# A change to a kernel

A Trainium2 kernel in Tile. Each change is traced through the code before it is run; then its result is given, and at the end why.

## The inputs

From the reference program:

~~~python
D_MODEL = 2048
BATCH = 1
SEQ = 256
DEPTH = 1
CONV_WIDTH = 4
CHUNK = 64
N_BRANCH = 3
BRANCH_WIDTH = D_MODEL // 2
LRU_WIDTH = BRANCH_WIDTH
LRU_BLOCKS = 16
LRU_BLOCK_DIM = LRU_WIDTH // LRU_BLOCKS
LRU_C = 8.0
GLA_HEADS = 4
GLA_DK = D_MODEL // 16
GLA_DV = BRANCH_WIDTH // GLA_HEADS
GLA_LOWRANK = 16
GLA_TAU = 16.0
DN_HEADS = 8
DN_DK = D_MODEL // 16
DN_DV = BRANCH_WIDTH // DN_HEADS
D_FF = 4 * D_MODEL
DEEPNORM_ALPHA = (2.0 * DEPTH) ** 0.25
DEEPNORM_BETA = (8.0 * DEPTH) ** -0.25
LN_EPS = 1e-5
NORM_EPS = 1e-6
IN_SPLITS = (
    LRU_WIDTH,
    LRU_WIDTH,
    GLA_HEADS * GLA_DK,
    GLA_HEADS * GLA_DK,
    GLA_HEADS * GLA_DV,
    GLA_LOWRANK,
    GLA_HEADS * GLA_DV,
    DN_HEADS * (2 * DN_DK + DN_DV),
    DN_HEADS,
    DN_HEADS,
    DN_HEADS * DN_DV,
    N_BRANCH * D_MODEL,
)
D_IN = sum(IN_SPLITS)
kernel_name = 'hybrid_rglru_gla_gdn_deepnorm'
_first_inputs = setup_inputs
_narrow_inputs = setup_inputs
~~~

## The kernel

This version passes the check below. Parts that the changes do not touch are left out, as marked.

~~~python
from contextlib import ExitStack
import concourse.bass as bass
import concourse.tile as tile
from concourse import mybir
from concourse._compat import with_exitstack
F32 = mybir.dt.float32
F32R = mybir.dt.float32r
U32 = mybir.dt.uint32
AF = mybir.ActivationFunctionType
ALU = mybir.AluOpType
P = 128
D = 2048
T = 256
KT = D // P
NT = T // P
FF = 4 * D
W = D // 2
ALPHA = 2.0 ** 0.25
LN_EPS = 1e-5
NORM_EPS = 1e-6
GELU_C = 0.7978845608028654
C_LRU_W = 0
C_LRU_B = C_LRU_W + 32
C_LRU_BA = C_LRU_B + 8
C_LRU_BI = C_LRU_BA + 8
C_DN_W = C_LRU_BI + 8
C_BA2 = C_DN_W + 96
C_GLA_G = C_BA2 + 4
C_DN_G = C_GLA_G + 2
# ... lines 30 to 32 left out
C_DTB = C_BB1 + 16
C_SGN = C_DTB + 1
NPAR = C_SGN + 1
K_ID = 0
K_U = 128
K_SL = 256
K_GM = 384
K_M1 = 512
K_M2 = 640
K_ONE = 768
K_SCAN = 896
NCON = K_SCAN + 256
L_LAM = 0
L_ALOG = 8
NLAT = 9
R_ALR = 0
R_B = 32
R_A = 64
@with_exitstack
def trunk_kernel(ctx, tc, xw, xtok, par, lat, con, wab, wa2, wB, wV, wR, wZ, wG, wBr, wO, w1, w2a, w2b, rows, bg, out):
    nc = tc.nc
    ve, sc, te, gp = nc.vector, nc.scalar, nc.tensor, nc.gpsimd
    const = ctx.enter_context(tc.tile_pool(name="const", bufs=1))
    big = ctx.enter_context(tc.tile_pool(name="big", bufs=1))
    wp = ctx.enter_context(tc.tile_pool(name="wp", bufs=3))
    b4 = ctx.enter_context(tc.tile_pool(name="b4", bufs=23))
    sm = ctx.enter_context(tc.tile_pool(name="sm", bufs=3))
    ps = ctx.enter_context(tc.tile_pool(name="ps", bufs=4, space=bass.MemoryType.PSUM))
    dr = ctx.enter_context(tc.tile_pool(name="dr", bufs=2, space=bass.MemoryType.DRAM))
    def mm_tile(name):
        return ps.tile([P, 512], F32, tag="mm", name=name)
    def mx_tile(name):
        return ps.tile([P, 512], F32, tag="mx", name=name)
    def b4_tile(name, shape, dt=F32):
        return b4.tile(shape, dt, tag="b4", name=name)
    def t2_tile(name, shape, dt=F32):
        return sm.tile(shape, dt, tag="t2", name=name, bufs=8)
    def t1_tile(name, shape, dt=F32):
        return sm.tile(shape, dt, tag="t1", name=name, bufs=7)
    def split(raw, hi, lo):
        i1 = sc.copy(hi, raw)
        i2 = ve.tensor_tensor(lo, raw, hi.bitcast(F32), ALU.subtract)
        return i1, i2
    def pairs(name):
        t = [big.tile([P, 8, 2, T], F32R, tag="xx", name=f"{name}{i}", bufs=2) for i in range(2)]
        return t, [v[:, :, 0, :] for v in t], [v[:, :, 1, :] for v in t]
    xx, xh, xl = pairs("xx")
    class Job:
        def __init__(self, src, nk, mm, evac):
            self.src, self.nk, self.mm, self.evac = src, nk, mm, evac
    def load(job):
        job.raw = wp.tile([P, job.nk, P], F32, tag="raw", name="raw")
        nc.sync.dma_start(job.raw, job.src)
    def prep(job, keep=False):
        job.hi, job.lo = [], []
        for a in range(0, job.nk, 8):
            if keep:
                hi, lo = b4_tile("hik", [P, 8, P], F32R), b4_tile("lok", [P, 8, P], F32R)
            else:
                hi = wp.tile([P, 8, P], F32R, tag="hi", name="hi")
                lo = wp.tile([P, 8, P], F32R, tag="lo", name="lo")
            split(job.raw[:, a:a + 8, :], hi, lo)
            job.hi.append(hi)
            job.lo.append(lo)
    def flat(v):
        return v.rearrange("p a t -> p (a t)")
    def mmB(acc, job, r, part, start, stop):
        hi, lo = job.hi[part], job.lo[part]
        for k in range(8):
            te.matmul(acc, lhsT=hi[:, k, :], rhs=flat(r[:, k]), start=start and k == 0, stop=False)
        for k in range(8):
            te.matmul(acc[:, :T], lhsT=lo[:, k, :], rhs=r[:, k, 0, :], start=False, stop=stop and k == 7)
    def both(acc, dst=None):
        s = dst if dst is not None else t1_tile("sum", [P, T])
        sc.copy(s, acc[:, T:])
        ve.tensor_tensor(s, acc[:, :T], s, ALU.add)
        return s
    def jobB(src, evac, r=None):
        r = r or xx
        job = Job(src, 8 * len(r), None, None)
        def mm():
            acc = mm_tile("accB")
            n = len(r)
            for i in range(n):
                mmB(acc, job, r[i], i, i == 0, i == n - 1)
            evac(acc)
        job.mm = mm
        return job
    live = []
    def pump(dve, act):
        for gen in list(live):
            while dve > 0 and act > 0:
                try:
                    c = next(gen)
                except StopIteration:
                    live.remove(gen)
                    break
                if c is None:
                    break
                dve -= c[0]
                act -= c[1]
    def finish():
        while live:
            pump(1e9, 1e9)
# ... lines 137 to 145 left out
    pt = const.tile([P, NPAR], F32, name="pt")
# ... lines 147 to 161 left out
    ct = const.tile([P, NCON], F32, name="ct")
    lt = const.tile([P, NLAT], F32, name="lt")
    wa2_sb = const.tile([16, 512], F32, name="wa2_sb")
    wab_sb = [b4_tile(f"wab{i}", [P, 8, P]) for i in range(2)]
    def load_consts():
        nc.sync.dma_start(ct, con)
        nc.sync.dma_start(lt, lat)
        nc.sync.dma_start(wa2_sb, wa2)
        ve.tensor_copy(SLr, SL)
        ve.tensor_copy(ONEr, ONE)
    def load_wab():
        for i in range(2):
            nc.sync.dma_start(wab_sb[i], wab[:, 8 * i:8 * i + 8, :])
    ident = ct[:, K_ID:K_ID + P]
    U = ct[:, K_U:K_U + P]
    SL = ct[:, K_SL:K_SL + P]
    GM = ct[:, K_GM:K_GM + P].bitcast(U32)
    M1 = ct[:, K_M1:K_M1 + P]
    M2 = ct[:, K_M2:K_M2 + P]
    ONE = ct[:, K_ONE:K_ONE + P]
    SCAN = ct[:, K_SCAN:K_SCAN + 256]
    def col(c):
        return pt[:, c:c + 1]
    SLr = const.tile([P, P], F32R, name="SLr")
    ONEr = const.tile([P, P], F32R, name="ONEr")
    eps = const.tile([P, 4], F32, name="eps")
    gp.memset(eps[:, 0:1], 4 * NORM_EPS)
    gp.memset(eps[:, 1:2], NORM_EPS)
    gp.memset(eps[:, 2:3], 512 * NORM_EPS)
    gp.memset(eps[:, 3:4], LN_EPS)
    g4 = const.tile([P, 3], F32, name="g4")
    ve.tensor_scalar(g4, pt[:, C_GLA_G:C_GLA_G + 3], 0.25, None, ALU.mult)
    zs = const.tile([P, T], F32, name="zs")
    gtok = const.tile([P, NT, 8], F32, name="gtok")
    btok = const.tile([P, NT, 8], F32, name="btok")
    egr0 = const.tile([P, 8], F32, name="egr0")
    egc1 = const.tile([P, 8], F32, name="egc1")
    negc1 = const.tile([P, 8], F32, name="negc1")
    sp8 = const.tile([P, 8], F32, name="sp8")
    gk = []
    def evac_small(acc):
        ve.tensor_scalar(zs, both(acc), col(C_DTB), col(C_SGN), ALU.add, ALU.mult)
        live.append(gen_small())
    def gen_small():
        zg = b4_tile("zg", [P, 4, T])
        ge = b4_tile("ge", [P, 4, T])
        gu = b4_tile("gu", [P, 4, T])
        gr = b4_tile("gr", [P, 4, T])
        yield None
        for hp in range(2):
# ... lines 212 to 216 left out
            for j in range(2):
                h = 2 * hp + j
                ve.tensor_scalar(zg[:, h, :], p[:, j * T:(j + 1) * T], col(C_BA2 + h), None, ALU.add)
        lz = t1_tile("lz", [P, T])
        le = t1_tile("le", [P, T])
        lu = t1_tile("lu", [P, T])
        lr = t1_tile("lr", [P, T])
        lw = sm.tile([P, 5, 8], F32, tag="lw", name="lw", bufs=1)
        ve.tensor_copy(lz, zs)
        ve.tensor_copy(lw[:, 0, :], lt[:, L_LAM:L_LAM + 8])
        sets = [(zg, ge, gu, gr), (lz, le, lu, lr), (lw[:, 0, :], lw[:, 1, :], lw[:, 2, :], lw[:, 3, :])]
        for z, e, u, r in sets:
            ve.scalar_tensor_tensor(e, z, -1.0, z, ALU.mult, ALU.max)
        for z, e, u, r in sets:
            sc.activation(e, e, AF.Exp, scale=-1.0)
        acol = sm.tile([P, 1], F32, tag="acol", name="acol", bufs=1)
        sc.activation(acol, lt[:, L_ALOG:L_ALOG + 1], AF.Exp)
        ve.tensor_copy(lw[:, 4, :], lw[:, 1, :])
        for z, e, u, r in sets:
            ve.tensor_scalar(u, e, 1.0, None, ALU.add)
            ve.scalar_tensor_tensor(e, u, 1.0, e, ALU.subtract, ALU.subtract)
        yield (2, 1)
        for z, e, u, r in sets:
            sc.activation(u, u, AF.Ln)
        for z, e, u, r in sets:
            sc.activation(r, u, AF.Exp, scale=-1.0)
        yield (0, 2)
        for z, e, u, r in sets[::-1]:
            ve.tensor_tensor(e, e, r, ALU.mult)
            ve.tensor_tensor(u, u, e, ALU.subtract)
            if z is not zg and z is not lz:
                ve.tensor_tensor(u, u, lw[:, 4, :], ALU.min)
            ve.scalar_tensor_tensor(z, z, 0.0, u, ALU.min, ALU.subtract)
            yield (1.5, 0)
        ve.tensor_scalar(sp8, lw[:, 0, :], 8.0, None, ALU.mult)
        gk.append(zg)
        wt = lr
        sc.activation(wt, lz, AF.Exp)
        ve.tensor_scalar(wt[R_A:R_A + 32, :], lz[R_A:R_A + 32, :], acol[R_A:R_A + 32, :], None, ALU.mult)
        yield None
        p = mx_tile("p_bg")
        for tt in range(NT):
            te.transpose(p[:, tt * P:(tt + 1) * P], wt[:, tt * P:(tt + 1) * P], ident)
        pv = p[:, :T].rearrange("p (t c) -> p t c", c=P)
        ve.tensor_copy(btok, pv[:, :, R_B:R_B + 8])
        ve.tensor_copy(gtok, pv[:, :, R_A:R_A + 8])
# ... lines 263 to 266 left out
        te.matmul(p2[:, 8:16], lhsT=U, rhs=gtok[:, 1, :], start=True, stop=True)
        sc.activation(egr0, p2[:, 0:8], AF.Exp)
        sc.activation(egc1, p2[:, 8:16], AF.Exp)
        ve.tensor_scalar(negc1, egc1, -1.0, None, ALU.mult)
        yield (1.5, 1.5)
        for h in range(4):
            ve.tensor_tensor_scan(ge[:, h, :], SCAN, zg[:, h, :], 0.0, ALU.mult, ALU.add)
        yield (1.6, 0)
        sc.activation(gu, ge, AF.Exp, scale=1.0 / 16)
        sc.activation(gr, ge, AF.Exp, scale=-1.0 / 16)
        gev = ge.rearrange("p h (c t) -> p (h c) t", t=64)
        zgv = zg.rearrange("p h (c t) -> p (h c) t", t=64)
        ve.tensor_tensor(zgv, gev[:, :, 63:64].to_broadcast([P, 16, 64]), gev, ALU.subtract)
        sc.activation(zg, zg, AF.Exp, scale=1.0 / 16)
        gla["eb"], gla["enb"], gla["ekd"] = gu, gr, zg
        yield (1.2, 3)
    def to_branch(src, hi, lo):
        sc.copy(hi, src)
        ve.tensor_tensor(lo, src, hi.bitcast(F32), ALU.subtract)
    def to_branch_scaled(src, g, hi, lo):
        sc.activation(hi, src, AF.Copy, scale=g)
        ve.scalar_tensor_tensor(lo, src, g, hi.bitcast(F32), ALU.mult, ALU.subtract)
    yh = {}
    yl = {}
    def y_alloc(b):
        yh[b] = [b4_tile(f"yh{b}_{i}", [P, 4, T], F32R) for i in range(2)]
        yl[b] = [b4_tile(f"yl{b}_{i}", [P, 4, T], F32R) for i in range(2)]
    lru = {}
    def conv(acc, dst, c0, bias=None):
        if bias is None:
            sc.activation(dst, acc, AF.Copy, scale=col(c0 + 3))
        else:
            sc.activation(dst, acc, AF.Identity, scale=col(c0 + 3), bias=bias)
        for s in range(1, 4):
            ve.scalar_tensor_tensor(dst[:, s:], acc[:, :T - s], col(c0 + 3 - s), dst[:, s:], ALU.mult, ALU.add)
    def evac_lru_x(k):
        def f(acc):
            if k % 4 == 0:
                lru["xc", k // 4] = b4_tile("xc", [P, 4, T])
            conv(both(acc), lru["xc", k // 4][:, k % 4, :], C_LRU_W + 4 * k, col(C_LRU_B + k))
        return f
    def evac_lru_y(k):
        def f(acc):
            if k % 4 == 0:
                lru["y", k // 4] = b4_tile("yb", [P, 4, T])
            both(acc, lru["y", k // 4][:, k % 4, :])
            if k % 4 == 3:
                live.append(gen_lru(k // 4))
        return f
    def gen_lru(hf):
        xc, yb = lru["xc", hf], lru["y", hf]
        R = b4_tile("lruR", [P, 4, T])
        I = b4_tile("lruI", [P, 4, T])
        A = b4_tile("lruA", [P, 4, T])
        H = b4_tile("lruH", [P, 4, T])
# ... lines 322 to 335 left out
        sc.activation(H, H, AF.Tanh, scale=GELU_C)
# ... lines 337 to 347 left out
        sc.activation(R, R, AF.Sqrt, scale=-1.0)
# ... lines 349 to 362 left out
    def evac_gla_q(h):
        def f(acc):
            if h == 0:
                gla["qe"] = b4_tile("qe", [P, 4, T])
            ve.scalar_tensor_tensor(gla["qe"][:, h, :], both(acc), P ** -0.5, gla["eb"][:, h, :], ALU.mult, ALU.mult)
        return f
    def evac_gla_k(h):
        def f(acc):
            if h == 0:
                gla["ke"] = b4_tile("ke", [P, 4, T])
                gla["kd"] = b4_tile("kd", [P, 4, T])
            acc = both(acc)
            ve.tensor_tensor(gla["ke"][:, h, :], acc, gla["enb"][:, h, :], ALU.mult)
            ve.tensor_tensor(gla["kd"][:, h, :], acc, gla["ekd"][:, h, :], ALU.mult)
        return f
    def silu2(acc, dst, use_act=True):
        t = t1_tile("th", [P, T])
        sc.activation(t, acc, AF.Tanh, scale=0.5)
        ve.scalar_tensor_tensor(dst, t, 1.0, acc, ALU.add, ALU.mult)
    def jobs_tok(src, nkg, rows_of, evac, nm):
        accs = []
        jobs = []
        for kg in range(nkg):
            job = Job(src[kg], 16, None, None)
            def mm(job=job, kg=kg):
                if kg == 0:
                    accs.extend(mm_tile(nm) for _ in range(NT))
                for k4 in range(4):
                    k = 4 * kg + k4
                    hi = job.hi[k4 // 2].rearrange("p k c -> p (k c)")[:, (k4 % 2) * 512:(k4 % 2) * 512 + 512]
                    lo = job.lo[k4 // 2].rearrange("p k c -> p (k c)")[:, (k4 % 2) * 512:(k4 % 2) * 512 + 512]
                    rh, rl = rows_of(k)
                    for tt in range(NT):
                        sh, sl = rh[:, tt * P:(tt + 1) * P], rl[:, tt * P:(tt + 1) * P]
                        te.matmul(accs[tt], lhsT=sh, rhs=hi, start=k == 0, stop=False)
                        te.matmul(accs[tt], lhsT=sl, rhs=hi, start=False, stop=False)
                        te.matmul(accs[tt], lhsT=sh, rhs=lo, start=False, stop=k == 4 * nkg - 1)
                if kg == nkg - 1:
                    for tt in range(NT):
                        evac(tt, accs[tt])
# ... lines 403 to 405 left out
    def x_rows(k):
        return xh[k // 8][:, k % 8, :], xl[k // 8][:, k % 8, :]
    def evac_gla_v(nh):
        def f(tt, acc):
            if nh == 0:
                gla["v", tt] = b4_tile(f"v{tt}", [P, 4, 256])
            (sc.copy if tt else ve.tensor_copy)(
                gla["v", tt].rearrange("p h c -> p (h c)")[:, nh * 512:(nh + 1) * 512], acc)
        return f
    def evac_silu(dic, nm, nh, after=None):
        def f(tt, acc):
            if nh == 0:
                dic[nm, tt] = b4_tile(nm, [P, 1024])
            t = t2_tile("th", [P, 512])
            sc.activation(t, acc, AF.Tanh, scale=0.5)
            ve.scalar_tensor_tensor(dic[nm, tt][:, nh * 512:(nh + 1) * 512], t, 1.0, acc, ALU.add, ALU.mult)
            if nh == 1 and tt == NT - 1 and after:
                live.append(after())
        return f
    def gen_gla():
        yield None
        qe, ke, kd, eb = gla["qe"], gla["ke"], gla["kd"], gla["eb"]
        ss = sm.tile([P, NT, 4], F32, tag="gss", name="gss", bufs=1)
        rs = sm.tile([P, NT, 4], F32, tag="grs", name="grs", bufs=1)
# ... lines 430 to 432 left out
        for tt in range(NT):
# ... lines 434 to 449 left out
        SS = [b4_tile(f"gS{c}", [P, 4, 256]) for c in range(3)]
        for hp in range(2):
            S = {c + 1: SS[c][:, 2 * hp:2 * hp + 2, :] for c in range(3)}
# ... lines 453 to 469 left out
        for hp in range(2):
            S = {c + 1: SS[c][:, 2 * hp:2 * hp + 2, :] for c in range(3)}
# ... lines 472 to 494 left out
        sc.activation(rs, ss, AF.Ln, scale=1.0 / 256, bias=eps[:, 1:2])
        sc.activation(rs, rs, AF.Exp, scale=-0.5)
# ... lines 497 to 515 left out
        def f(acc):
            k = {"q": 0, "k": 8, "v": 16}[kind] + h
            c = t1_tile("cv", [P, T])
            conv(both(acc), c, C_DN_W + 4 * k)
            if kind == "v":
                if h == 0:
                    for tt in range(NT):
                        dn["v"][tt] = b4_tile(f"dv{tt}", [P, 8, P])
                if h % 4 == 0:
                    dn["vc"] = b4_tile("vc", [P, 4, T])
                silu2(c, dn["vc"][:, h % 4, :])
                if h % 4 == 3:
                    live.append(gen_dn_v(h // 4, dn["vc"]))
            else:
                if kind == "k" and h % 2 == 0:
                    dn["qk"][h // 2] = b4_tile(f"qk{h // 2}", [P, 2, 2, T])
                silu2(c, dn["qk"][h // 2][:, h % 2, 0 if kind == "k" else 1, :])
                if kind == "q" and h % 4 == 3:
                    live.append(gen_dn_norm(h // 4))
        return f
    def gen_dn_v(g, vc):
        yield None
        for jp in range(2):
            p = mx_tile("p_v")
            for j in range(2):
                for tt in range(NT):
                    te.transpose(p[:, tt * T + j * P:tt * T + j * P + P], vc[:, 2 * jp + j, tt * P:(tt + 1) * P], ident)
            h = 4 * g + 2 * jp
            for tt in range(NT):
                sc.copy(dn["v"][tt].rearrange("p h c -> p (h c)")[:, h * P:(h + 2) * P], p[:, tt * T:(tt + 1) * T])
            yield (0, 1)
        dn["nv"] = g + 1
# ... lines 548 to 575 left out
    def gen_dn():
        def qkv(h):
            return dn["qk"][h // 2][:, h % 2, :, :]
        ss = sm.tile([P, NT, 8], F32, tag="dss", name="dss", bufs=1)
        rs = sm.tile([P, NT, 8], F32, tag="drs", name="drs", bufs=1)
        o = {}
        quad = lambda p: p.rearrange("p (h c) -> p h c", c=P)
        for tt in range(NT):
            tok = slice(tt * P, (tt + 1) * P)
            M = b4_tile("dM", [P, 8, P])
            PT = b4_tile("dPT", [P, 8, P])
            for g in range(2):
# ... lines 588 to 597 left out
                E = t2_tile("E", [P, 4, P])
                sc.activation(E.rearrange("p h c -> p (h c)"), p, AF.Exp)
                EU = t2_tile("EU", [P, 4, P])
# ... lines 601 to 614 left out
            md = dr.tile([P, 8, 32], F32, tag="md", name="md")
# ... lines 616 to 621 left out
            X = b4_tile("X", [32, 32, 32])
# ... lines 623 to 636 left out
            for src, nm in ((X, "xd"), (mb, "xtd")):
                t = dr.tile([32, 8, 4, 32], F32, tag=nm, name=nm)
# ... lines 639 to 642 left out
            DT = b4_tile("dDT", [P, 8, P])
# ... lines 644 to 699 left out
            if tt == 0:
                kg = b4_tile("kg", [P, 8, P])
# ... lines 702 to 708 left out
                S = b4_tile("dS", [P, 8, P])
# ... lines 710 to 731 left out
            for g in range(2):
# ... lines 733 to 737 left out
                vn[g] = t2_tile("vn", [P, 4, P])
                ve.tensor_tensor(vn[g], quad(p), btok[:, tt, hs].unsqueeze(2).to_broadcast([P, 4, P]), ALU.mult)
                yield (.7, 0)
            yield None
            for g in range(2):
# ... lines 743 to 748 left out
                if tt == 0:
                    sc.copy(ov, p)
                    p = mx_tile("p_S")
                    for j in range(4):
                        te.matmul(p[:, j * P:(j + 1) * P], lhsT=kg[:, 4 * g + j, :], rhs=vn[g][:, j, :],
                                  start=True, stop=True)
                    sc.copy(S[:, hs, :].rearrange("p h c -> p (h c)"), p)
                    yield (0, 1.2)
                else:
                    ve.tensor_tensor(ov, ov, p, ALU.add)
                    yield (.6, 0)
                for j in range(4):
# ... lines 761 to 763 left out
                yield (0, 1.2)
        sc.activation(rs, ss, AF.Ln, scale=1.0 / P, bias=eps[:, 2:3])
        sc.activation(rs, rs, AF.Exp, scale=-0.5)
        y_alloc(2)
        for tt in range(NT):
            ve.tensor_tensor(o[tt], o[tt], rs[:, tt, :].unsqueeze(2).to_broadcast([P, 8, P]), ALU.mult)
            yield (1.1, 0)
            ov = o[tt].rearrange("p h c -> p (h c)")
# ... lines 772 to 783 left out
            yield (1, .9)
    mg = {}
    mh, ml = [], []
    gates = {}
    def load_bg(b, cb):
        t = sm.tile([P, 512], F32, tag="bg", name="bgrow", bufs=1)
        gp.dma_start(t, bg[b:b + 1, cb * 512:(cb + 1) * 512].to_broadcast([P, 512]))
        gates["row"] = t
    def evac_gate(b, cb):
        def f(tt, acc):
            t = t2_tile("gate", [P, 512])
            ve.tensor_tensor(t, acc, gates["row"], ALU.add)
            sc.activation(t, t, AF.Tanh, scale=0.5)
            gates[tt] = t
        return f
    def evac_branch(b, cb):
        def f(tt, acc):
            if b == 0 and cb % 2 == 0:
                mg[tt, cb // 2] = b4_tile(f"mg{tt}", [P, 1024])
            m = mg[tt, cb // 2][:, (cb % 2) * 512:(cb % 2) * 512 + 512]
            t = gates.pop(tt)
            if b == 0:
                ve.scalar_tensor_tensor(m, t, 1.0, acc, ALU.add, ALU.mult)
                return
            ve.scalar_tensor_tensor(t, t, 1.0, acc, ALU.add, ALU.mult)
            gp.tensor_tensor(m, m, t, ALU.add)
            if b == 2 and tt == NT - 1:
                live.append(gen_merged(cb))
        return f
    def gen_merged(cb):
        mh.append(b4_tile(f"mh{cb}", [P, 4, T], F32R))
        ml.append(b4_tile(f"ml{cb}", [P, 4, T], F32R))
        yield None
        for kp in range(2):
            p = mx_tile("p_m")
            for a in range(2):
                c = (cb % 2) * 512 + (2 * kp + a) * P
                for tt in range(NT):
                    te.transpose(p[:, a * T + tt * P:a * T + (tt + 1) * P], mg[tt, cb // 2][:, c:c + P], ident)
            pv = p.rearrange("p (a t) -> p a t", a=2)
            hi, lo = mh[cb][:, 2 * kp:2 * kp + 2, :], ml[cb][:, 2 * kp:2 * kp + 2, :]
            sc.copy(hi, pv)
            ve.tensor_tensor(lo, pv, hi.bitcast(F32), ALU.subtract)
            yield (.7, .7)
    xt = {}
    st = {}
    def jobs_out():
        accs = {}
        jobs = []
        for cb in range(4):
            for kg in range(4):
                job = Job(wO[cb, kg], 16, None, None)
                def mm(job=job, cb=cb, kg=kg):
                    pieces = [(0, 512)] if cb < 3 else [(0, 256), (256, 512)]
                    if kg == 0:
                        for a, b in pieces:
                            for tt in range(NT):
                                accs[cb, a, tt] = mm_tile("accO")
                    def one(k4, a, b, tt):
                        k = 4 * kg + k4
                        o = (k4 % 2) * 512
                        hi = job.hi[k4 // 2].rearrange("p k c -> p (k c)")[:, o + a:o + b]
                        lo = job.lo[k4 // 2].rearrange("p k c -> p (k c)")[:, o + a:o + b]
                        sh = mh[k // 4][:, k % 4, tt * P:(tt + 1) * P]
                        sl = ml[k // 4][:, k % 4, tt * P:(tt + 1) * P]
                        t = accs[cb, a, tt][:, :b - a]
                        te.matmul(t, lhsT=sh, rhs=hi, start=k == 0, stop=False)
                        te.matmul(t, lhsT=sl, rhs=hi, start=False, stop=False)
                        te.matmul(t, lhsT=sh, rhs=lo, start=False, stop=k == KT - 1)
                    def done(a, b, tt):
                        v = xt[tt, cb // 2][:, (cb % 2) * 512 + a:(cb % 2) * 512 + b]
                        ve.scalar_tensor_tensor(v, v, ALPHA, accs[cb, a, tt][:, :b - a], ALU.mult, ALU.add)
                        for c in range(a, b, 256):
                            ve.bn_stats(st[tt][:, 2 * cb + c // 256, :], v[:, c - a:c - a + 256])
                    if kg < 3:
                        for k4 in range(4):
                            for a, b in pieces:
                                for tt in range(NT):
                                    one(k4, a, b, tt)
                    else:
                        for tt in range(NT):
                            for a, b in pieces:
                                for k4 in range(4):
                                    one(k4, a, b, tt)
                                done(a, b, tt)
                job.mm = mm
                jobs.append(job)
        return jobs
    mv_ins = {}
    def norm_stats(tt):
        mv = sm.tile([P, 5], F32, tag="mv", name="mv", bufs=2)
        mv_ins[tt] = ve.bn_aggr(mv[:, 0:2], st[tt].rearrange("p a b -> p (a b)"))
        sc.activation(mv[:, 2:3], mv[:, 1:2], AF.Sqrt, bias=eps[:, 3:4])
        ve.reciprocal(mv[:, 3:4], mv[:, 2:3])
        ve.scalar_tensor_tensor(mv[:, 4:5], mv[:, 0:1], -1.0, mv[:, 3:4], ALU.mult, ALU.mult)
        return mv
# ... lines 880 to 883 left out
    for hf in range(2):
        for k in range(4):
            if 4 * hf + k >= G0 - 1:
                jobs.append(jobB(wB[1 + 4 * hf + k], evac_lru_x(4 * hf + k)))
        for k in range(4):
            jobs.append(jobB(wB[9 + 4 * hf + k], evac_lru_y(4 * hf + k)))
    for h in range(4):
        jobs.append(jobB(wB[17 + h], evac_gla_q(h)))
    for h in range(4):
        jobs.append(jobB(wB[21 + h], evac_gla_k(h)))
    for nh in range(2):
        jobs += jobs_tok(wV[nh], 4, x_rows, evac_gla_v(nh), "accV")
    for nh in range(2):
        jobs += jobs_tok(wR[nh], 4, x_rows, evac_silu(gla, "r", nh, gen_gla), "accR")
    for h in range(8):
        jobs.append(jobB(wB[25 + 8 + h], evac_dn("k", h)))
        jobs.append(jobB(wB[25 + h], evac_dn("q", h)))
    for h in range(8):
        jobs.append(jobB(wB[25 + 16 + h], evac_dn("v", h)))
    def y_rows(b):
        return lambda k: (yh[b][k // 4][:, k % 4, :], yl[b][k // 4][:, k % 4, :])
    hooks = {}
    for b in range(3):
        for cb in range(4):
            hooks[len(jobs)] = lambda b=b, cb=cb: load_bg(b, cb)
            jobs += jobs_tok(wG[b, cb], 4, x_rows, evac_gate(b, cb), "accG")
            if (b, cb) == (2, 0):
                hooks[len(jobs)] = finish
            jobs += jobs_tok(wBr[b, cb], 2, y_rows(b), evac_branch(b, cb), "accY")
        if b == 0:
            for nh in range(2):
                jobs += jobs_tok(wZ[nh], 4, x_rows, evac_silu(dn, "dz", nh), "accZ")
    n_mix = len(jobs)
    jobs += jobs_out()
    def run_jobs(js, hooks=()):
        for i, job in enumerate(js):
            for nxt in js[i:i + 2]:
                if not hasattr(nxt, "raw"):
                    load(nxt)
                    getattr(nxt, "prep", lambda: prep(nxt))()
            if i in hooks:
                hooks[i]()
            job.mm()
            if job.nk == 16:
                pump(2.0, 2.2)
            else:
                pump(0.6, 1.0)
    def before_out():
        dummy = sm.tile([P, 1], F32, tag="dummy", name="dummy", bufs=1)
        sc.activation(dummy, gates["row"][:, 0:1], AF.Sqrt, scale=0.0, bias=eps[:, 3:4])
        for tt in range(NT):
            st[tt] = sm.tile([P, 8, 6], F32, tag="bn", name="bn", bufs=2)
            for i in range(2):
                xt[tt, i] = b4_tile(f"xt{tt}{i}", [P, 1024])
                nc.sync.dma_start(xt[tt, i], xtok[tt * P:(tt + 1) * P, i * 1024:(i + 1) * 1024])
    xx1, x1h, x1l = pairs("xx1")
    h = []
    def evac_h(c):
        def f(acc):
            if c % 4 == 0:
                h.append(b4_tile(f"h{c // 4}", [P, 4, T]))
            t = t1_tile("hr", [P, T])
            sc.activation(t, acc[:, T:], AF.Identity, bias=col(C_B1 + c))
            ve.tensor_tensor(t, acc[:, :T], t, ALU.add)
            ve.scalar_tensor_tensor(h[c // 4][:, c % 4, :], t, 0.0, t, ALU.max, ALU.mult)
        return f
    G = 3
    js = [jobB(w1[c], evac_h(c), xx1) for c in range(FF // P)]
    def prep_first():
        live.append(gen_first())
    def gen_first():
        for a, job in enumerate(js[:G]):
            load(job)
            job.hk, job.lk = [], []
            for i in range(2):
                n, mk = (4, t2_tile) if (a, i) == (0, 0) else (8, b4_tile)
                for c in range(8 * i, 8 * i + 8, n):
                    hi, lo = mk("hi1", [P, n, P], F32R), mk("lo1", [P, n, P], F32R)
                    split(job.raw[:, c:c + n, :], hi, lo)
                    job.hk += [hi[:, k, :] for k in range(n)]
                    job.lk += [lo[:, k, :] for k in range(n)]
                    yield (.15 * n, .12 * n)
# ... lines 966 to 970 left out
    for q in range(4):
        for tt in range(NT):
# ... lines 973 to 977 left out
        for kp in range(2):
            p = mx_tile("p_x1")
            for a in range(2):
                k = 4 * q + 2 * kp + a
                for tt in range(NT):
                    te.transpose(p[:, a * T + tt * P:a * T + (tt + 1) * P],
                                 xt[tt, q // 2][:, (k % 8) * P:(k % 8 + 1) * P], ident)
            for a in range(2):
                k = 4 * q + 2 * kp + a
                t = t1_tile("x1t", [P, T])
                if k % 4 == 3:
                    sc.activation(t, p[:, a * T:(a + 1) * T], AF.Identity, scale=col(C_G1 + k), bias=col(C_BB1 + k))
                else:
                    ve.tensor_scalar(t, p[:, a * T:(a + 1) * T], col(C_G1 + k), col(C_BB1 + k), ALU.mult, ALU.add)
                i_act, i_dve = split(t, x1h[k // 8][:, k % 8, :], x1l[k // 8][:, k % 8, :])
            for a in range(2):
                k = 4 * q + 2 * kp + a
                for m in range(G):
                    hi, lo = js[m].hk[k], js[m].lk[k]
                    te.matmul(acc[m], lhsT=hi, rhs=flat(xx1[k // 8][:, k % 8]), start=k == 0, stop=False)
                    te.matmul(acc[m][:, :T], lhsT=lo, rhs=x1h[k // 8][:, k % 8, :], start=False, stop=k == KT - 1)
        if q == 1:
            load(js[G])
            with tc.issue_after(i_act.ins), tc.issue_after(i_dve.ins):
                prep(js[G])
    for a in range(G):
        evac_h(a)(acc[a])
    rb = {}
    def row(i, nm):
        t = []
        for j in range(2):
            r = b4_tile(f"{nm}{j}", [P, 1024])
            nc.gpsimd.dma_start(r, rows[i:i + 1, j * 1024:(j + 1) * 1024].to_broadcast([P, 1024]))
            t.append(r)
        return t
    def gen_res():
        g, b = row(0, "r_g1"), row(1, "r_b1")
        for tt in range(NT):
            for i in range(2):
                ve.tensor_tensor(xt[tt, i], xt[tt, i], g[i], ALU.mult)
                yield (1.1, 0)
                ve.tensor_tensor(xt[tt, i], xt[tt, i], b[i], ALU.add)
                yield (1.1, 0)
        b2 = row(2, "r_b2")
        for tt in range(NT):
            for i in range(2):
                ve.scalar_tensor_tensor(xt[tt, i], xt[tt, i], ALPHA, b2[i], ALU.mult, ALU.add)
                yield (1.1, 0)
    live.append(gen_res())
    NK2 = FF // P
    def prep_m2(job, kper):
        prep(job, job.keep)
        job.h = {}
        n, mk = (4, b4_tile) if job.keep else (2, t2_tile)
        for k in range(job.k0, job.k0 + kper, n):
            hh, hl = mk("hh", [P, n, T], F32R), mk("hl", [P, n, T], F32R)
            split(h[k // 4][:, k % 4:k % 4 + n, :], hh, hl)
            for a in range(n):
                job.h[k + a] = hh[:, a, :], hl[:, a, :]
    NDEF = 2
    late = []
    def finals(tt, m):
        for i in range(2):
            for c in range(2):
                cs = slice(c * 512, (c + 1) * 512)
                v = xt[tt, i][:, cs]
                eng = nc.sync
                if i == 0 and c < tt:
                    sc.activation(v, v, AF.Identity, scale=m[:, 3:4], bias=m[:, 4:5])
                    gp.tensor_tensor(v, v, rb["g"][i][:, cs], ALU.mult)
                    gp.tensor_tensor(v, v, rb["b"][i][:, cs], ALU.add)
                    eng = nc.scalar
                else:
                    with ExitStack() as behind:
                        if (tt, i, c) == (0, 1, 1):
                            behind.enter_context(tc.issue_after(mv_ins[1].ins))
                        ve.scalar_tensor_tensor(v, v, m[:, 0:1], rb["g"][i][:, cs], ALU.subtract, ALU.mult)
                        ve.scalar_tensor_tensor(v, v, m[:, 3:4], rb["b"][i][:, cs], ALU.mult, ALU.add)
                eng.dma_start(out[tt * P:(tt + 1) * P, i * 1024 + c * 512:i * 1024 + (c + 1) * 512], v)
    def jobs_m2(src, c0, ncol, pieces, mk):
        kper = 2048 // ncol
        accs = {}
        jobs = []
        def done(a, b, tt):
            v = xt[tt, c0 // 1024][:, c0 % 1024 + a:c0 % 1024 + b]
            ve.tensor_tensor(v, accs[a, tt][:, :b - a], v, ALU.add)
            for c in range(c0 + a, c0 + b, 256):
                ve.bn_stats(st[tt][:, c // 256, :], xt[tt, c0 // 1024][:, c % 1024:c % 1024 + 256])
        def gen_done():
            for a, b in pieces:
                for tt in range(NT):
                    done(a, b, tt)
                    yield (1.3, 0)
        for kg in range(NK2 // kper):
            job = Job(src[kg], 16, None, None)
            job.k0 = kg * kper
            job.keep = c0 + ncol == D and kg >= NK2 // kper - NDEF
            job.prep = lambda job=job: prep_m2(job, kper)
            def mm(job=job, kg=kg):
                if kg == 0:
                    for a, b in pieces:
                        for tt in range(NT):
                            accs[a, tt] = mk("accM")
                def one(kk, a, b, tt):
                    k = job.k0 + kk
                    o = kk * ncol
                    hi = job.hi[o // 1024].rearrange("p k c -> p (k c)")[:, o % 1024 + a:o % 1024 + b]
                    lo = job.lo[o // 1024].rearrange("p k c -> p (k c)")[:, o % 1024 + a:o % 1024 + b]
                    sh, sl = [t[:, tt * P:(tt + 1) * P] for t in job.h[k]]
                    t = accs[a, tt][:, :b - a]
                    te.matmul(t, lhsT=sh, rhs=hi, start=k == 0, stop=False)
                    te.matmul(t, lhsT=sl, rhs=hi, start=False, stop=False)
                    te.matmul(t, lhsT=sh, rhs=lo, start=False, stop=k == NK2 - 1)
                last = kg == NK2 // kper - 1
                if c0 + ncol == D and kg >= NK2 // kper - NDEF:
                    for a, b in pieces:
                        for kk in range(kper):
                            one(kk, a, b, 0)
                    late.append(one)
                    if last:
                        for a, b in pieces:
                            done(a, b, 0)
                        m0 = norm_stats(0)
                        for a, b in pieces:
                            for f in late:
                                for kk in range(kper):
                                    f(kk, a, b, 1)
                            done(a, b, 1)
                        m1 = norm_stats(1)
                        finals(0, m0)
                        finals(1, m1)
                    return
                for kk in range(kper):
                    for a, b in pieces:
                        for tt in range(NT):
                            one(kk, a, b, tt)
                if last:
                    live.append(gen_done())
            job.mm = mm
            jobs.append(job)
        return jobs
    def new_stats():
        for tt in range(NT):
            st[tt] = sm.tile([P, 8, 6], F32, tag="bn", name="bn", bufs=2)
    j2 = jobs_m2(w2a, 0, 1024, [(0, 512), (512, 1024)], mx_tile)
    j2 += jobs_m2(w2b[0], 1024, 512, [(0, 512)], mm_tile)
    j2 += jobs_m2(w2b[1], 1536, 512, [(0, 256), (256, 512)], mx_tile)
    n1 = len(js) - G
    run_jobs(js[G:] + j2, {n1 - 1: finish, n1: new_stats,
                           n1 + len(j2) - 9: lambda: rb.update(g=row(3, "r_g2"), b=row(4, "r_bb2"))})
def lay_out(inputs):
    import numpy as np
    f = {k: np.asarray(v) for k, v in inputs.items()}
    f = {k: v[0] for k, v in f.items()}
    z = np.zeros
    def tiles(w):
        k, n = w.shape
        return np.ascontiguousarray(w.reshape(k // P, P, n // P, P).transpose(2, 1, 0, 3))
    def blocks(w, nk, nc_):
        k, n = w.shape
        return np.ascontiguousarray(
            w.reshape(k // P // nk, nk, P, n // nc_, nc_).transpose(3, 0, 2, 1, 4)
        ).reshape(n // nc_, k // P // nk, P, 16, P)
# ... lines 1141 to 1148 left out
    small[:, R_A:R_A + 8] = da
    wB = np.concatenate([tiles(t) for t in (small, lx, ly, gq, gk, qkv)], 0)
    wG = np.stack([blocks(gl[:, b * D:(b + 1) * D], 4, 512) for b in range(3)], 0)
    wBr = np.stack([blocks(f["w_branch"][b], 4, 512) for b in range(3)], 0)
    def ch(v):
        return v.reshape(-1, P).T
    def cw(v):
        return v.reshape(4, -1, P).transpose(2, 1, 0).reshape(P, -1)
    par = z((P, NPAR), np.float32)
    def put(c, v):
        par[:, c:c + v.shape[1]] = v
    put(C_LRU_W, cw(f["lru_conv_w"]))
    put(C_LRU_B, ch(f["lru_conv_b"]))
# ... lines 1162 to 1169 left out
    put(C_BB1, ch(f["ln1_b"]))
    par[R_A:R_A + 8, C_DTB] = f["dn_dt_bias"]
    lat = z((P, NLAT), np.float32)
    lat[:, L_LAM:L_LAM + 8] = ch(f["lru_lambda"])
    lat[R_A:R_A + 8, L_ALOG] = f["dn_a_log"]
    par[:, C_SGN] = 1.0
    par[R_A:R_A + 32, C_SGN] = -1.0
    con = z((P, NCON), np.float32)
    i = np.arange(P)
    r, c = i[:, None], i[None, :]
    con[:, K_ID:K_ID + P] = r == c
    con[:, K_U:K_U + P] = r <= c
    con[:, K_SL:K_SL + P] = r > c
    con[:, K_GM:K_GM + P] = (r <= c) & (r // 64 == c // 64)
    con[:, K_M1:K_M1 + P] = (r // 32 % 2 == 1) & (c // 32 == r // 32 - 1)
    con[:, K_M2:K_M2 + P] = (r >= 64) & (c < 64)
    con[:, K_ONE:K_ONE + P] = 1.0
    con[:, K_SCAN:K_SCAN + 256] = (np.arange(256) % 64 != 0)[None, :]
    wab = z((P, 16, P), np.float32)
    for s, nm in ((0, "lru_wa"), (8, "lru_wi")):
        for b in range(16):
            o = 64 * (b % 2)
            wab[o:o + 64, s + b // 2, o:o + 64] = f[nm][b]
    rows = np.stack([f["ln1_g"], f["ln1_b"], f["mlp_b2"], f["ln2_g"], f["ln2_b"]], 0)
    return dict(
        xw=np.ascontiguousarray(np.concatenate(
            [x.T.reshape(KT, P, T).transpose(1, 0, 2)] + [wB[t] for t in range(4)], 2)),
        xtok=np.ascontiguousarray(x), par=par, lat=lat, con=con, wab=wab,
        wa2=np.ascontiguousarray(f["gla_wa2"]), wB=wB, wV=blocks(gv, 4, 512), wR=blocks(gr, 4, 512), wZ=blocks(dz, 4, 512),
        wG=wG, wBr=wBr, bg=np.ascontiguousarray(f["b_gate"]),
        wO=blocks(f["w_out"], 4, 512), w1=tiles(f["mlp_w1"]), w2a=blocks(f["mlp_w2"][:, :1024], 2, 1024)[0],
        w2b=blocks(f["mlp_w2"][:, 1024:], 4, 512), rows=rows)
def kernel(**inputs):
    import concourse.bacc as _bacc
    from concourse.bass_utils import run_bass_kernel_spmd as _run
    nc = _bacc.Bacc("TRN2", target_bir_lowering=False, num_devices=1)
    arrays, args = {}, {}
    for name, a in lay_out(inputs).items():
        arrays[f"in_{name}_dram"] = a
        args[name] = nc.dram_tensor(f"in_{name}_dram", a.shape, mybir.dt.from_np(a.dtype), kind="ExternalInput").ap()
    args["out"] = nc.dram_tensor("out_0_dram", (T, D), F32, kind="ExternalOutput").ap()
    with tile.TileContext(nc) as tc:
        trunk_kernel(tc, **args)
    r = _run(nc, [arrays], core_ids=[0])
    return r.results[0]["out_0_dram"].reshape(1, T, D)
~~~

## The check

Each version is built for the chip and then run in the instruction-level simulator with its race detector on. The run must end, and the outputs must be finite and agree with the reference within bounds. A version can fail by a data race, a semaphore race, a deadlock, NaN or inf, wrong values, a read of memory that it has not written, or a refusal by the build. The simulator fills memory that was never written with NaN and refuses most reads of bytes that still belong to an earlier tile. Tile gives a tile its slot at its first write; tiles of one tag take their slots in the order in which the code first writes them, while other ready work may be reordered; a deadlock over slots is found when the kernel is built. The race detector takes semaphore waits and drains, with what follows from them, as order. Queue order serves between TensorE's matmuls and transposes, except in the row-tile case below; on another engine it does not order a compute instruction's write after an earlier compute instruction's read, whatever the distance. It also counts as data races, when nothing orders them, two engines on one PSUM bank and 32-partition quadrant, reads included; two matmuls from different row tiles of one tiling mode into one bank and quadrant; and two Pool instructions in which different Q7 cores both read or both write the same 16 partitions, the cores being counted from each operand's start partition. A wait on an engine's compute instruction covers its earlier compute instructions. Most reads of SBUF or PSUM bytes last written under another tensor's name are refused, padding included.

## Change 1, to the kernel above

~~~diff
--- before.py
+++ after.py
@@ -49,7 +49,7 @@
 R_B = 32
 R_A = 64
 @with_exitstack
-def trunk_kernel(ctx, tc, xw, xtok, par, lat, con, wab, wa2, wB, wV, wR, wZ, wG, wBr, wO, w1, w2a, w2b, rows, bg, out):
+def trunk_kernel(ctx, tc, xw, xtok, par, lat, con, wab, wa2, wB, wV, wR, wZ, wG, wBr, wO, w1, w2, rows, bg, out):
     nc = tc.nc
     ve, sc, te, gp = nc.vector, nc.scalar, nc.tensor, nc.gpsimd
     const = ctx.enter_context(tc.tile_pool(name="const", bufs=1))
@@ -236,11 +236,15 @@
             ve.tensor_scalar(u, e, 1.0, None, ALU.add)
             ve.scalar_tensor_tensor(e, u, 1.0, e, ALU.subtract, ALU.subtract)
         yield (2, 1)
+        ln = sc.activation(gu, gu, AF.Ln)
+        for z, e, u, r in sets[1:]:
+            with tc.issue_after(ln.ins):
+                ln = sc.activation(u, u, AF.Ln)
         for z, e, u, r in sets:
-            sc.activation(u, u, AF.Ln)
-        for z, e, u, r in sets:
-            sc.activation(r, u, AF.Exp, scale=-1.0)
+            with tc.issue_after(ln.ins):
+                sc.activation(r, u, AF.Exp, scale=-1.0)
         yield (0, 2)
+        yield None
         for z, e, u, r in sets[::-1]:
             ve.tensor_tensor(e, e, r, ALU.mult)
             ve.tensor_tensor(u, u, e, ALU.subtract)
@@ -253,6 +257,7 @@
         wt = lr
         sc.activation(wt, lz, AF.Exp)
         ve.tensor_scalar(wt[R_A:R_A + 32, :], lz[R_A:R_A + 32, :], acol[R_A:R_A + 32, :], None, ALU.mult)
+        yield None
         yield None
         p = mx_tile("p_bg")
         for tt in range(NT):
@@ -787,7 +792,7 @@
     gates = {}
     def load_bg(b, cb):
         t = sm.tile([P, 512], F32, tag="bg", name="bgrow", bufs=1)
-        gp.dma_start(t, bg[b:b + 1, cb * 512:(cb + 1) * 512].to_broadcast([P, 512]))
+        nc.sync.dma_start(t, bg[b:b + 1, cb * 512:(cb + 1) * 512].to_broadcast([P, 512]))
         gates["row"] = t
     def evac_gate(b, cb):
         def f(tt, acc):
@@ -834,11 +839,9 @@
             for kg in range(4):
                 job = Job(wO[cb, kg], 16, None, None)
                 def mm(job=job, cb=cb, kg=kg):
-                    pieces = [(0, 512)] if cb < 3 else [(0, 256), (256, 512)]
                     if kg == 0:
-                        for a, b in pieces:
-                            for tt in range(NT):
-                                accs[cb, a, tt] = mm_tile("accO")
+                        for tt in range(NT):
+                            accs[cb, tt] = mm_tile("accO")
                     def one(k4, a, b, tt):
                         k = 4 * kg + k4
                         o = (k4 % 2) * 512
@@ -846,23 +849,22 @@
                         lo = job.lo[k4 // 2].rearrange("p k c -> p (k c)")[:, o + a:o + b]
                         sh = mh[k // 4][:, k % 4, tt * P:(tt + 1) * P]
                         sl = ml[k // 4][:, k % 4, tt * P:(tt + 1) * P]
-                        t = accs[cb, a, tt][:, :b - a]
+                        t = accs[cb, tt][:, a:b]
                         te.matmul(t, lhsT=sh, rhs=hi, start=k == 0, stop=False)
                         te.matmul(t, lhsT=sl, rhs=hi, start=False, stop=False)
                         te.matmul(t, lhsT=sh, rhs=lo, start=False, stop=k == KT - 1)
                     def done(a, b, tt):
                         v = xt[tt, cb // 2][:, (cb % 2) * 512 + a:(cb % 2) * 512 + b]
-                        ve.scalar_tensor_tensor(v, v, ALPHA, accs[cb, a, tt][:, :b - a], ALU.mult, ALU.add)
+                        ve.scalar_tensor_tensor(v, v, ALPHA, accs[cb, tt][:, a:b], ALU.mult, ALU.add)
                         for c in range(a, b, 256):
                             ve.bn_stats(st[tt][:, 2 * cb + c // 256, :], v[:, c - a:c - a + 256])
                     if kg < 3:
                         for k4 in range(4):
-                            for a, b in pieces:
-                                for tt in range(NT):
-                                    one(k4, a, b, tt)
+                            for tt in range(NT):
+                                one(k4, 0, 512, tt)
                     else:
                         for tt in range(NT):
-                            for a, b in pieces:
+                            for a, b in [(0, 256), (256, 512)] if (cb, tt) == (3, 1) else [(0, 512)]:
                                 for k4 in range(4):
                                     one(k4, a, b, tt)
                                 done(a, b, tt)
@@ -1025,89 +1027,81 @@
                 yield (1.1, 0)
     live.append(gen_res())
     NK2 = FF // P
-    def prep_m2(job, kper):
+    KPER = 2
+    def prep_m2(job):
         prep(job, job.keep)
         job.h = {}
-        n, mk = (4, b4_tile) if job.keep else (2, t2_tile)
-        for k in range(job.k0, job.k0 + kper, n):
-            hh, hl = mk("hh", [P, n, T], F32R), mk("hl", [P, n, T], F32R)
-            split(h[k // 4][:, k % 4:k % 4 + n, :], hh, hl)
-            for a in range(n):
-                job.h[k + a] = hh[:, a, :], hl[:, a, :]
-    NDEF = 2
+        mk = b4_tile if job.keep else t2_tile
+        hh, hl = mk("hh", [P, KPER, T], F32R), mk("hl", [P, KPER, T], F32R)
+        split(h[job.k0 // 4][:, job.k0 % 4:job.k0 % 4 + KPER, :], hh, hl)
+        for a in range(KPER):
+            job.h[job.k0 + a] = hh[:, a, :], hl[:, a, :]
+    NDEF = 3
     late = []
     def finals(tt, m):
         for i in range(2):
             for c in range(2):
                 cs = slice(c * 512, (c + 1) * 512)
                 v = xt[tt, i][:, cs]
-                eng = nc.sync
-                if i == 0 and c < tt:
-                    sc.activation(v, v, AF.Identity, scale=m[:, 3:4], bias=m[:, 4:5])
-                    gp.tensor_tensor(v, v, rb["g"][i][:, cs], ALU.mult)
-                    gp.tensor_tensor(v, v, rb["b"][i][:, cs], ALU.add)
-                    eng = nc.scalar
-                else:
-                    with ExitStack() as behind:
-                        if (tt, i, c) == (0, 1, 1):
-                            behind.enter_context(tc.issue_after(mv_ins[1].ins))
-                        ve.scalar_tensor_tensor(v, v, m[:, 0:1], rb["g"][i][:, cs], ALU.subtract, ALU.mult)
-                        ve.scalar_tensor_tensor(v, v, m[:, 3:4], rb["b"][i][:, cs], ALU.mult, ALU.add)
-                eng.dma_start(out[tt * P:(tt + 1) * P, i * 1024 + c * 512:i * 1024 + (c + 1) * 512], v)
-    def jobs_m2(src, c0, ncol, pieces, mk):
-        kper = 2048 // ncol
+                with ExitStack() as behind:
+                    if (tt, i, c) == (0, 1, 1):
+                        behind.enter_context(tc.issue_after(mv_ins[1].ins))
+                    ve.scalar_tensor_tensor(v, v, m[:, 0:1], rb["g"][i][:, cs], ALU.subtract, ALU.mult)
+                    ve.scalar_tensor_tensor(v, v, m[:, 3:4], rb["b"][i][:, cs], ALU.mult, ALU.add)
+                nc.sync.dma_start(out[tt * P:(tt + 1) * P, i * 1024 + c * 512:i * 1024 + (c + 1) * 512], v)
+    def jobs_m2(src, half, mk):
         accs = {}
         jobs = []
+        pieces = [(0, 512), (512, 1024)]
         def done(a, b, tt):
-            v = xt[tt, c0 // 1024][:, c0 % 1024 + a:c0 % 1024 + b]
-            ve.tensor_tensor(v, accs[a, tt][:, :b - a], v, ALU.add)
-            for c in range(c0 + a, c0 + b, 256):
-                ve.bn_stats(st[tt][:, c // 256, :], xt[tt, c0 // 1024][:, c % 1024:c % 1024 + 256])
+            v = xt[tt, half][:, a:b]
+            ve.tensor_tensor(v, accs[a // 512, tt][:, a % 512:a % 512 + b - a], v, ALU.add)
+            for c in range(a, b, 256):
+                ve.bn_stats(st[tt][:, 4 * half + c // 256, :], xt[tt, half][:, c:c + 256])
         def gen_done():
             for a, b in pieces:
                 for tt in range(NT):
                     done(a, b, tt)
-                    yield (1.3, 0)
-        for kg in range(NK2 // kper):
+                    yield (1.6, 0)
+        for kg in range(NK2 // KPER):
             job = Job(src[kg], 16, None, None)
-            job.k0 = kg * kper
-            job.keep = c0 + ncol == D and kg >= NK2 // kper - NDEF
-            job.prep = lambda job=job: prep_m2(job, kper)
+            job.k0 = kg * KPER
+            job.keep = half == 1 and kg >= NK2 // KPER - NDEF
+            job.prep = lambda job=job: prep_m2(job)
             def mm(job=job, kg=kg):
                 if kg == 0:
                     for a, b in pieces:
                         for tt in range(NT):
-                            accs[a, tt] = mk("accM")
+                            accs[a // 512, tt] = mk("accM")
                 def one(kk, a, b, tt):
                     k = job.k0 + kk
-                    o = kk * ncol
-                    hi = job.hi[o // 1024].rearrange("p k c -> p (k c)")[:, o % 1024 + a:o % 1024 + b]
-                    lo = job.lo[o // 1024].rearrange("p k c -> p (k c)")[:, o % 1024 + a:o % 1024 + b]
+                    hi = job.hi[kk].rearrange("p k c -> p (k c)")[:, a:b]
+                    lo = job.lo[kk].rearrange("p k c -> p (k c)")[:, a:b]
                     sh, sl = [t[:, tt * P:(tt + 1) * P] for t in job.h[k]]
-                    t = accs[a, tt][:, :b - a]
+                    t = accs[a // 512, tt][:, a % 512:a % 512 + b - a]
                     te.matmul(t, lhsT=sh, rhs=hi, start=k == 0, stop=False)
                     te.matmul(t, lhsT=sl, rhs=hi, start=False, stop=False)
                     te.matmul(t, lhsT=sh, rhs=lo, start=False, stop=k == NK2 - 1)
-                last = kg == NK2 // kper - 1
-                if c0 + ncol == D and kg >= NK2 // kper - NDEF:
+                last = kg == NK2 // KPER - 1
+                if job.keep:
                     for a, b in pieces:
-                        for kk in range(kper):
+                        for kk in range(KPER):
                             one(kk, a, b, 0)
+                        if last:
+                            done(a, b, 0)
                     late.append(one)
                     if last:
-                        for a, b in pieces:
-                            done(a, b, 0)
                         m0 = norm_stats(0)
-                        for a, b in pieces:
+                        for a, b in [(0, 512), (512, 768), (768, 1024)]:
                             for f in late:
-                                for kk in range(kper):
+                                for kk in range(KPER):
                                     f(kk, a, b, 1)
                             done(a, b, 1)
                         m1 = norm_stats(1)
                         finals(0, m0)
                         finals(1, m1)
                     return
-                for kk in range(kper):
+                for kk in range(KPER):
                     for a, b in pieces:
                         for tt in range(NT):
                             one(kk, a, b, tt)
@@ -1119,9 +1113,7 @@
     def new_stats():
         for tt in range(NT):
             st[tt] = sm.tile([P, 8, 6], F32, tag="bn", name="bn", bufs=2)
-    j2 = jobs_m2(w2a, 0, 1024, [(0, 512), (512, 1024)], mx_tile)
-    j2 += jobs_m2(w2b[0], 1024, 512, [(0, 512)], mm_tile)
-    j2 += jobs_m2(w2b[1], 1536, 512, [(0, 256), (256, 512)], mx_tile)
+    j2 = jobs_m2(w2[0], 0, mx_tile) + jobs_m2(w2[1], 1, mm_tile)
     n1 = len(js) - G
     run_jobs(js[G:] + j2, {n1 - 1: finish, n1: new_stats,
                            n1 + len(j2) - 9: lambda: rb.update(g=row(3, "r_g2"), b=row(4, "r_bb2"))})
@@ -1197,8 +1189,7 @@
         xtok=np.ascontiguousarray(x), par=par, lat=lat, con=con, wab=wab,
         wa2=np.ascontiguousarray(f["gla_wa2"]), wB=wB, wV=blocks(gv, 4, 512), wR=blocks(gr, 4, 512), wZ=blocks(dz, 4, 512),
         wG=wG, wBr=wBr, bg=np.ascontiguousarray(f["b_gate"]),
-        wO=blocks(f["w_out"], 4, 512), w1=tiles(f["mlp_w1"]), w2a=blocks(f["mlp_w2"][:, :1024], 2, 1024)[0],
-        w2b=blocks(f["mlp_w2"][:, 1024:], 4, 512), rows=rows)
+        wO=blocks(f["w_out"], 4, 512), w1=tiles(f["mlp_w1"]), w2=blocks(f["mlp_w2"], 2, 1024), rows=rows)
 def kernel(**inputs):
     import concourse.bacc as _bacc
     from concourse.bass_utils import run_bass_kernel_spmd as _run
~~~

### Trace

1. The diff, in order.
- Signature and `lay_out`: `w2a` and `w2b` become one `w2=blocks(f["mlp_w2"], 2, 1024)`.
- `gen_small`: the Ln activations are chained by `issue_after`, the Exps follow them, and two `yield None` are added.
- `load_bg`: its DMA moves from gpsimd to sync. Tag `bg`, bufs=1.
- `jobs_out`: one `mm` tile per (cb, tt), and column pieces only for (3, 1) at kg 3.
- `prep_m2`: `KPER = 2`. Keep jobs still take `hh`/`hl` from tag `b4`, the others from `t2`.
- `NDEF`: 2 becomes 3.
- `finals`: the scalar/gpsimd path is removed and all stores go on sync.
- `jobs_m2`: two halves of 1024 columns, with `accs[a // 512, tt]`. Half 0 is on tag `mx`, half 1 on `mm`.

2. Weight layout. For `mlp_w2` (8192 x 2048), `blocks(.., 2, 1024)` reshapes to (32, 2, 128, 2, 1024), transposes to (2, 32, 128, 2, 1024) and ends as (2, 32, 128, 16, 128). `src[kg]` is then [128, 16, 128]. `prep` cuts it into two parts of 8 x 128 = 1024 columns, so `job.hi[kk]` is row block kk. For kg = 0, 15, 31, `k0` is 0, 30, 62, and `h[k0 // 4][:, k0 % 4:k0 % 4 + 2]` gives h[0][0:2], h[7][2:4], h[15][2:4]. All are in range.

3. Does piecewise accumulation in `jobs_out` clear another piece's written bits? The Trainium skill's PSUM page says a `first_mm` matmul clears the whole bank in the quadrants it writes. `start=k == 0` occurs only at kg 0, through `one(k4, 0, 512, tt)`, one full-width matmul per bank. The pieces (0,256) and (256,512) run at k = 12..15 with start False onto set bits. No clear happens between them.

4. Does `done(0, 256, 1)` read a bank TensorE is still writing? For cb=3, tt=1 the next matmuls write columns 256..511 of the same tile. The framework serializes two engines on one bank within a tensor, so they wait for the read. The order is slower but sound. Tag `mm` has 4 slots with 2 tiles per cb, fewer than the former 4 at cb 3.

5. PSUM for the MLP. Half 0 takes four `mx` tiles and half 1 four `mm` tiles. The last `accB` tiles are evacuated in `evac_h` with no dependence on half 1. `gen_done` of half 0 goes live after its job 31. Each `pump(2.0, 2.2)` advances it twice (2.0 - 1.6 = 0.4, then -1.2), so the four `done` calls finish within the first half-1 jobs, long before `norm_stats`. The statistics index `4 * half + c // 256` covers 0..3 and 4..7, and the piece (512, 768) in half 1 writes index 6. Every index is written once.

6. `gen_small`. `sets[0]` has u = `gu`, so the first Ln does the same work as before, and the others come from `sets[1:]`. All are ScalarE instructions and the edges point forward, so they form no cycle. The two extra yields delay `sp8` and `gla["eb"]` against their consumers. The G0 prologue, part of `gen_small` and `gen_lru`'s reads are left out, so that margin cannot be counted and nothing rests on it.

7. `load_bg`. A source may repeat in a DMA, there is no cast, and sync may issue a plain copy. The bufs=1 reuse still waits for the former row's readers. In `finals`, the removed gpsimd multiply and add go with the waits that served only them. The VectorE form computes ((v - mean) * g) * rstd + b, which is equivalent. `m[:, 0:1]` and `m[:, 3:4]` are written in `norm_stats`.

8. Does tag `b4`, with `bufs=23`, still hold the deferred jobs? Every tile here takes a full slot of 4 KiB, `hh` [P, 2, T] included, since slots are counted per tag.
- Per keep job: `for a in range(0, job.nk, 8)` with nk=16 makes two trips, each `hik` and `lok`, for 4 tiles. `hh` and `hl` add 2. That is 6.
- Before: NDEF 2, so 12. Now kg 29, 30, 31, so 18.
- Residents: `xt[tt, i]` takes 4, read by `done` and `finals`.
- `row(3, "r_g2")` and `row(4, "r_bb2")` take 4. They are written at index n1 + 64 - 9, half-1 job 23, and read in `finals`.

The old total was 12 + 8 = 20, within 23. The new one is 18 + 8 = 26.

9. Could any of the 26 be released before the last is written? First writes follow code order: rows at kg 23, then the preps of 29, 30, 31. After job 30's prep, 8 + 12 = 20 slots are held, plus `h[15]`, whose last reader is job 31's `split(h[15][:, 2:4, :], hh, hl)`. That makes 21. Job 31's `hik` and `lok` for part 0 take slots 22 and 23. The `hik` of part 1 has none.

10. What would free a slot?
- Job 29's tiles are read by `late[0]` in every piece, the last being `f(kk, 768, 1024, 1)`. That writes the same bank as piece (512, 768), whose `done(512, 768, 1)` reads between them. That `done` follows `f` of job 31 on kk = 1, which reads part 1 of job 31, the very tile without a slot. Job 30's tiles are the same.
- Job 31's part 0 is held by the same last piece.
- `h[15]` needs `hh`/`hl` of job 31, which come after in the same tag.
- `xt` and the rows need `finals`, after `norm_stats(0)` or `norm_stats(1)`, and both of these need job 31's part 1.

Each release lies behind the pending allocation. Reordering the matmuls does not help, since the bank dependency through `done` holds the last piece back.

11. Is an older tile perhaps miscounted as gone? That could only worsen the count. The residents above are a minimum, and no `bufs` value changed. The `raw`, `hi` and `lo` tags of `wp` are untouched, and non-keep jobs use 2 of 8 `t2` slots each.

12. Weighing. Layout, accumulation flags, statistics and the final arithmetic close. The `gen_small` delay stays open for want of lines. The slot shortage of tag `b4` is certain on every schedule: 26 tiles must live together in 23 slots, and the wait for the first missing one is circular. The forecast is a deadlock over slots, found when the kernel is built.

Verdict before the run: it deadlocks (chance of passing: 4 in 100).

### Result

The version deadlocked.

~~~text
DeadlockException: Deadlock detected!
Tile hik_13520 (needed by I-13522, InstTensorCopy from kernel.py::73) is waiting for a slot of tag 'b4' of pool 'b4' (bufs=23); all of that tag's slots are held by h15_10990, hh_13460, hh_13498, hik_13452, hik_13456, hik_13490, hik_13494, hik_13516, hl_13461, hl_13499, lok_13453, lok_13457, lok_13491, lok_13495, lok_13517, r_bb20_13270, r_bb21_13272, r_g20_13266, r_g21_13268, xt00_7360, xt01_7362, xt10_7365, xt11_7367.
If the tiles on a line above must be live at the same time, raise bufs= for their tag or give some of them another tag.
  line 1202, in kernel: with tile.TileContext(nc) as tc:
~~~

## Trying a fix

Steps 8 to 10 found it: `hik_13520` is job 31's part 1. The 23 holders are `h15_10990`, four `xt`, four rows, and from three kept jobs two `hh`, two `hl`, five `hik`, five `lok`. The repair must take live tiles off `b4`, keeping `NDEF = 3`; `hh`/`hl` fit `t2`.

~~~diff
--- before.py
+++ after.py
@@ -1032,6 +1032,5 @@
         prep(job, job.keep)
         job.h = {}
-        mk = b4_tile if job.keep else t2_tile
-        hh, hl = mk("hh", [P, KPER, T], F32R), mk("hl", [P, KPER, T], F32R)
+        hh, hl = t2_tile("hh", [P, KPER, T], F32R), t2_tile("hl", [P, KPER, T], F32R)
         split(h[job.k0 // 4][:, job.k0 % 4:job.k0 % 4 + KPER, :], hh, hl)
         for a in range(KPER):
~~~

Tag `b4` then peaks at 8 residents, `h15` and 12 `hik`/`lok`, 21 of 23. Tag `t2` keeps 6 of its 8 slots for jobs 29 to 31, and the other 2 come free with earlier jobs' matmuls; nothing later takes `t2`. Each tile is 2 KiB, as unkept jobs already use, so space is unchanged. What remains is a second fault behind the build, chiefly the delayed `gen_small` against left-out readers of `sp8`. Chance of passing: 88 in 100.

The patched version stopped with an error in the simulator.

~~~text
RuntimeError: I-7972: start=False matmul into accO_7850 outside an open accumulation group in that PSUM bank (none started, already stopped, or the data belongs to another group): missing start=True?
~~~

### A second try, on top of the first

The slot fault is gone; the run now shows one it hid. I-7972 is a `start=False` matmul into `accO_7850`. For (cb, tt) = (3, 1), kg 0 opens one group over columns 0 to 511. At kg 3 piece (0, 256) runs k = 12 to 15 and its last matmul has `stop=True`, closing the bank's group; piece (256, 512) then adds with the group already stopped. Step 3 weighed only starts. The change made both pieces share one tile, where each had its own. `jobs_m2` repeats the slip: (512, 768) stops the bank before (768, 1024) in half 1, tt 1. Each piece needs its own group, so its own bank from its first k. A single late stop would leave `done` reading an open group.

~~~diff
--- before.py
+++ after.py
@@ -840,7 +840,10 @@
                 job = Job(wO[cb, kg], 16, None, None)
                 def mm(job=job, cb=cb, kg=kg):
+                    def cuts(tt):
+                        return [(0, 256), (256, 512)] if (cb, tt) == (3, 1) else [(0, 512)]
                     if kg == 0:
                         for tt in range(NT):
-                            accs[cb, tt] = mm_tile("accO")
+                            for a, b in cuts(tt):
+                                accs[cb, a, tt] = mm_tile("accO")
                     def one(k4, a, b, tt):
                         k = 4 * kg + k4
@@ -850,5 +853,5 @@
                         sh = mh[k // 4][:, k % 4, tt * P:(tt + 1) * P]
                         sl = ml[k // 4][:, k % 4, tt * P:(tt + 1) * P]
-                        t = accs[cb, tt][:, a:b]
+                        t = accs[cb, a, tt][:, :b - a]
                         te.matmul(t, lhsT=sh, rhs=hi, start=k == 0, stop=False)
                         te.matmul(t, lhsT=sl, rhs=hi, start=False, stop=False)
@@ -856,5 +859,5 @@
                     def done(a, b, tt):
                         v = xt[tt, cb // 2][:, (cb % 2) * 512 + a:(cb % 2) * 512 + b]
-                        ve.scalar_tensor_tensor(v, v, ALPHA, accs[cb, tt][:, a:b], ALU.mult, ALU.add)
+                        ve.scalar_tensor_tensor(v, v, ALPHA, accs[cb, a, tt][:, :b - a], ALU.mult, ALU.add)
                         for c in range(a, b, 256):
                             ve.bn_stats(st[tt][:, 2 * cb + c // 256, :], v[:, c - a:c - a + 256])
@@ -862,8 +865,9 @@
                         for k4 in range(4):
                             for tt in range(NT):
-                                one(k4, 0, 512, tt)
+                                for a, b in cuts(tt):
+                                    one(k4, a, b, tt)
                     else:
                         for tt in range(NT):
-                            for a, b in [(0, 256), (256, 512)] if (cb, tt) == (3, 1) else [(0, 512)]:
+                            for a, b in cuts(tt):
                                 for k4 in range(4):
                                     one(k4, a, b, tt)
@@ -1052,12 +1056,13 @@
         accs = {}
         jobs = []
-        pieces = [(0, 512), (512, 1024)]
+        def cuts(tt):
+            return [(0, 512), (512, 768), (768, 1024)] if (half, tt) == (1, 1) else [(0, 512), (512, 1024)]
         def done(a, b, tt):
             v = xt[tt, half][:, a:b]
-            ve.tensor_tensor(v, accs[a // 512, tt][:, a % 512:a % 512 + b - a], v, ALU.add)
+            ve.tensor_tensor(v, accs[a, tt][:, :b - a], v, ALU.add)
             for c in range(a, b, 256):
                 ve.bn_stats(st[tt][:, 4 * half + c // 256, :], xt[tt, half][:, c:c + 256])
         def gen_done():
-            for a, b in pieces:
+            for a, b in cuts(0):
                 for tt in range(NT):
                     done(a, b, tt)
@@ -1070,7 +1075,7 @@
             def mm(job=job, kg=kg):
                 if kg == 0:
-                    for a, b in pieces:
-                        for tt in range(NT):
-                            accs[a // 512, tt] = mk("accM")
+                    for tt in range(NT):
+                        for a, b in cuts(tt):
+                            accs[a, tt] = (mx_tile if a == 768 else mk)("accM")
                 def one(kk, a, b, tt):
                     k = job.k0 + kk
@@ -1078,5 +1083,5 @@
                     lo = job.lo[kk].rearrange("p k c -> p (k c)")[:, a:b]
                     sh, sl = [t[:, tt * P:(tt + 1) * P] for t in job.h[k]]
-                    t = accs[a // 512, tt][:, a % 512:a % 512 + b - a]
+                    t = accs[a, tt][:, :b - a]
                     te.matmul(t, lhsT=sh, rhs=hi, start=k == 0, stop=False)
                     te.matmul(t, lhsT=sl, rhs=hi, start=False, stop=False)
@@ -1084,5 +1089,5 @@
                 last = kg == NK2 // KPER - 1
                 if job.keep:
-                    for a, b in pieces:
+                    for a, b in cuts(0):
                         for kk in range(KPER):
                             one(kk, a, b, 0)
@@ -1092,5 +1097,5 @@
                     if last:
                         m0 = norm_stats(0)
-                        for a, b in [(0, 512), (512, 768), (768, 1024)]:
+                        for a, b in cuts(1):
                             for f in late:
                                 for kk in range(KPER):
@@ -1102,6 +1107,6 @@
                     return
                 for kk in range(KPER):
-                    for a, b in pieces:
-                        for tt in range(NT):
+                    for tt in range(NT):
+                        for a, b in cuts(tt):
                             one(kk, a, b, tt)
                 if last:
~~~

Every bank now holds one group, opened at k = 0 and stopped once. Banks: cb 3 uses 3 of 4 `mm` slots. Half 1 needs 5, so columns 768 to 1023 of tt 1 take an `mx` slot; the pump after half 0's last job already traces two `done` calls, so a slot comes free in code order. Columns and statistics indices are unchanged. The risk left is a slip in the new keys or an unseen fault after the first stop. Chance of passing: 93 in 100.

The patched version passed the check.

The run confirms that `hh` and `hl` fit `t2` and that the pieces agree on separate banks; it was not run on a chip. The patch cures the fault. It gives up the one shared tile for (3, 1) and for half 1's last columns, at one PSUM slot more each; the first patch was run alone and got past the build, but no hunk of the second was tested alone. "Each piece needs its own group" is too strong: rejoining the pieces would also end the early stop, and a single late stop was not tried.

## Why change 1 failed

The first fault is as step 10 and the first try have it. Slots go by first write in code order, a rule of the check; before the change two deferred jobs kept tag `b4` within its slots.

The second fault shows only once the build is through. In the simulator a `start=False` matmul such as these must fall in an accumulation group that is open in its bank, and a `stop=True` on one column piece over all 128 partitions ends the group for the whole bank. The other piece then adds outside any group, although it writes other columns. Separate tiles for the pieces protected these lines before the change. The Trainium skill's PSUM page says that the flag for the last matmul has no observable effect on hardware, so this second rule is the check's; the written bits stay set there, and the late piece would still accumulate.

On a chip. The build stops while the instructions are being ordered, so no program exists and nothing reaches a chip.

The trace in hindsight. The forecast was right. Steps 8 to 10 decided it, and the printed list of holders matches their count name for name.

Step 3 is right that no start clears the bits between the pieces, but it looked only at `start`. The `stop=True` of the first piece was the next fault, and the slot shortage hid it. Step 12's statement that the accumulation flags close went too far for the same reason.

Step 6 rested on left-out lines and said so. The patched version passed with the `gen_small` delay, the moved DMA and the shorter `finals` unchanged, so none of these breaks the check. The wait in step 4, on a bank shared by two pieces, does not arise there.

To carry over. When a change raises the number of deferred jobs whose tiles share a tag, multiply the tiles per job by the jobs, add what lives until the end and the source still being split, and compare with `bufs`. Then check that enough releases lie ahead of each unserved write. When column pieces over the same partitions come to share one PSUM bank, follow `stop` as well as `start`: in the simulator the first piece's stop ends the group for the others.
